# A change to a kernel

A Trainium2 kernel in raw Bass. Each change is traced through the code before it is run; then its result is given, and at the end why.

## The inputs

From the reference program:

~~~python
D_MODEL = 2048
BATCH = 1
SEQ = 256
DEPTH = 1
GRID_W = 64
CTX_LEN = 256
EPS = 1e-6
F32 = jnp.float32
SSD_D_INNER = 2048
SSD_HEADDIM = 64
SSD_HEADS = SSD_D_INNER // SSD_HEADDIM
SSD_GROUPS = 4
SSD_STATE = 128
SSD_CHUNK = 128
SSD_CONV = 5
SSD_GN = SSD_GROUPS * SSD_STATE
SSD_XBC = SSD_D_INNER + 2 * SSD_GN
HY_WIDTH = 2048
HY_ORDER = 2
HY_SHORT = 3
HY_EMB = 33
HY_BANDS = (HY_EMB - 1) // 2
HY_FILTER_HIDDEN = 64
HY_DECAY_TARGET = 1e-2
HY_FAST_DECAY_PCT = 0.3
HY_SLOW_DECAY_PCT = 1.5
N_BRANCH = 2
COL_Z = 0
COL_XBC = COL_Z + SSD_D_INNER
COL_DT = COL_XBC + SSD_XBC
COL_HY = COL_DT + 2 * SSD_HEADS
COL_GATE = COL_HY + (HY_ORDER + 1) * HY_WIDTH
IN_COLS = COL_GATE + N_BRANCH * D_MODEL
MOE_GROUPS = 4
MOE_PER_GROUP = 4
MOE_EXPERTS = MOE_GROUPS * MOE_PER_GROUP
MOE_HIDDEN = 512
MOE_TOPK = 2
kernel_name = 'hybrid_ssd_hyena_hmoe_dit_block'
~~~

The reference program's inputs, by name, type and shape:

~~~text
x: float32 [1, 256, 2048]
c: float32 [1, 2048]
ctx: float32 [1, 256, 2048]
c_ctx: float32 [2048]
ada_w: float32 [1, 2048, 12288]
ada_b: float32 [1, 12288]
norm1_g: float32 [1, 2048]
w_in: float32 [1, 2048, 15424]
ssd_conv_w: float32 [1, 5, 3072]
ssd_conv_b: float32 [1, 3072]
ssd_dt_bias: float32 [1, 2, 32]
ssd_a_log: float32 [1, 2, 32]
ssd_d: float32 [1, 32]
ssd_norm_g: float32 [1, 2048]
w_ssd_out: float32 [1, 2048, 2048]
hy_conv_w: float32 [1, 3, 6144]
hy_conv_b: float32 [1, 6144]
hy_f_w1: float32 [1, 33, 64]
hy_f_b1: float32 [1, 64]
hy_f_freq1: float32 [1, 64]
hy_f_w2: float32 [1, 64, 64]
hy_f_b2: float32 [1, 64]
hy_f_freq2: float32 [1, 64]
hy_f_w3: float32 [1, 64, 8192]
hy_bias: float32 [1, 2, 2048]
w_hy_out: float32 [1, 2048, 2048]
gate_b: float32 [1, 4096]
w_o: float32 [1, 2048, 2048]
norm2_g: float32 [1, 2048]
moe_w_rg: float32 [1, 2048, 4]
moe_b_rg: float32 [1, 4]
moe_w_re: float32 [1, 2048, 16]
moe_b_re: float32 [1, 16]
moe_w_gate: float32 [1, 16, 2048, 512]
moe_w_up: float32 [1, 16, 2048, 512]
moe_w_down: float32 [1, 16, 512, 2048]
final_g: float32 [2048]
~~~

## The kernel

This version passes the check below. Parts that the changes do not touch are left out, as marked.

~~~python
import math
from contextlib import ExitStack
import numpy as np
import concourse.bass as bass
from concourse import mybir
F32 = mybir.dt.float32
F32R = mybir.dt.float32r
ACT = mybir.ActivationFunctionType
ALU = mybir.AluOpType
AX_X = mybir.AxisListType.X
ds = bass.ds
P = 128
D = 2048
L = 256
KT = D // P
TT = L // P
GRID_W = 64
ROWS = L // GRID_W
EPS = 1e-6
HEADS, HDIM, GROUPS, STATE, CONV = 32, 64, 4, 128, 5
GH = HEADS // GROUPS
GC = GH * HDIM
XBC = D + 2 * GROUPS * STATE
# ... lines 24 to 29 left out
FILT, EMB = 64, 33
# ... lines 31 to 33 left out
RAW, HL = 8, 4
# ... lines 35 to 39 left out
VEC_ROWS = [("c", KT), ("c_ctx", KT), ("norm1_g", KT), ("ssd_conv_w", CONV * XBC // P), ("ssd_conv_b", XBC // P),
            ("hy_conv_w", HY_SHORT * 3 * KT), ("hy_conv_b", 3 * KT), ("gate_b", 2 * KT),
            ("ssd_norm_g", KT), ("ada_b", 2 * KT)]
VEC_AT, _n = {}, 0
for _name, _rows in VEC_ROWS:
    VEC_AT[_name] = _n
    _n += _rows
VEC_N = _n
VEC_SLOTS = -(-VEC_N // P)
def shape_constants():
    p, f = np.meshgrid(np.arange(P), np.arange(P), indexing="ij")
    tri = np.stack([p == f, p <= f, p >= f, p > f, p < f, p >= 0]).astype(np.float32)
# ... lines 52 to 54 left out
    feats = np.concatenate([t[:, None], np.cos(bands * w), -np.sin(bands * w)], axis=-1)
# ... lines 56 to 62 left out
    feats = np.concatenate([feats[order[n]] for n in (0, 2, 1, 3)])
# ... lines 64 to 68 left out
    at = L / 2 - 0.5 - n
# ... lines 70 to 81 left out
class Steps:
    def __init__(self, sem):
        self.sem, self.base, self.i, self.per, self.local = sem, 0, None, 0, 0
    def inc(self, ins):
        ins.then_inc(self.sem, 1)
        self.local += 1
        return self.at()
    def at(self, back=0):
        n = self.base + self.local - back
        return n if self.i is None else self.i * self.per + n
    def own(self, eng, ins):
        eng.wait_ge(self.sem, self.inc(ins))
# ... lines 94 to 98 left out
class Box:
    pass
def wview(w):
    return w.rearrange("(kt p) n -> p kt n", p=P)
class Stream:
    def __init__(self, k, sem):
        self.k, self.done = k, 0
        self.full = [sem(f"raw_full{s}") for s in range(RAW)]
        self.w_used, self.hi_ready, self.lo_ready = sem("w_used"), sem("hi_ready"), sem("lo_ready")
        self.base = 0
    def slot(self, j, a):
        return self.k.raw[:, j % RAW, :].rearrange("p (a n) -> p a n", a=a)
    def hi(self, j, a):
        return self.k.w_hi[:, j % HL, :].rearrange("p (a n) -> p a n", a=a)
    def lo(self, j, a):
        return self.k.w_lo[:, j % HL, :].rearrange("p (a n) -> p a n", a=a)
    def load(self, sp, j, src):
        sp.dma_start(self.slot(j, src.shape[1]), src).then_inc(self.full[j % RAW], 16)
    def wait_full(self, eng, i, per, j):
        eng.wait_ge(self.full[j % RAW], i * (16 * per // RAW) + 16 * (self.done // RAW + j // RAW + 1))
    def feed(self, sp, iters, per, src, used, following):
        base = self.base if used is self.lo_ready else 0
        def one(i, last):
            for j in range(per):
                if last and j + RAW >= per and following is None:
                    continue
                sp.wait_ge(used, i * per + (j + 1 + base))
# ... lines 126 to 135 left out
    def split_hi(self, act, i, per, j):
        self.wait_full(act, i, per, j)
        act.wait_ge(self.w_used, i * per + (j + 1 + self.base))
        act.activation(self.k.w_hi[:, j % HL, :], self.k.raw[:, j % RAW, :], ACT.Copy).then_inc(self.hi_ready, 1)
    def split_lo(self, dve, i, per, j):
        dve.wait_ge(self.hi_ready, i * per + (j + 1 + self.base))
        dve.tensor_tensor(self.k.w_lo[:, j % HL, :], self.k.raw[:, j % RAW, :],
                          self.k.w_hi[:, j % HL, :].bitcast(F32), ALU.subtract).then_inc(self.lo_ready, 1)
# ... lines 144 to 147 left out
def build(nc, io, consts):
    ctx = ExitStack()
    with ctx:
# ... lines 151 to 153 left out
        def place(name, shape, dt=F32, at=None):
            size = -(-4 * int(np.prod(shape[1:])) // 32) * 32
            where = addr[0] if at is None else at
            t = nc.alloc_sbuf_tensor_at(name, list(shape), dt, offset=where)
            assert where + size <= end, (name, where + size - end)
            if at is None:
                addr[0] += size
            k.where[name] = (where, where + size)
            return t
        def after(name):
            return k.where[name][1]
        def sem(name):
            return ctx.enter_context(nc.semaphore(name))
        def sems(phase, *names):
            return [sem(f"{phase}_{n}") for n in names]
        k.where = {}
        k.pool_turn = sem("pool_turn")
        k.own = Steps(sem("dve_own"))
        k.psum = [ctx.enter_context(nc.psum_tensor(f"bank{b}", [P, 512], F32)) for b in range(8)]
        k.raw = place("raw", [P, RAW, SUB])
        k.w_hi = place("w_hi", [P, HL, SUB], F32R)
        k.w_lo = place("w_lo", [P, HL, SUB], F32R)
        h_both = place("h", [P, 2, 2, KT, L], F32R)
        k.h_hi, k.h_lo = h_both[:, 0], h_both[:, 1]
# ... lines 178 to 180 left out
        k.tri = place("tri", [P, 6, P])
        k.ident, k.upper, k.lower, k.below, k.above, k.ones = (k.tri[:, n, :] for n in range(6))
        k.vcol = place("vcol", [P, VEC_SLOTS * P])
        k.modc = place("modc", [P, 2, KT, 2])
        k.cpad = place("cpad", [P, KT, 32])
        k.small = place("small", [P, 64])
        k.hmid = place("hmid", [P, L])
        free = addr[0]
        st = Stream(k, sem)
        def vec(name, tile, of=None):
# ... lines 191 to 194 left out
        def ada_src(i, j):
            return ada_w[:, j // 2:j // 2 + 1, ds(i * D + (j % 2) * SUB, SUB)]
        def ada_strips(pe, bank, j, w):
            kt = j // 2
            for n in range(2):
                strip = 2 * (j % 2) + n
                mm = pe.matmul(bank[32 * strip:32 * strip + 32, :], k.cpad[:, kt, :], w[:, 0, n * 512:(n + 1) * 512],
                               start=(kt == 0), stop=(kt == KT - 1))
            return mm
# ... lines 204 to 209 left out
        def xbc_src(i, j):
            return col_src(w_in, COL_XBC, 512, i, j)
        def z_src(i, j):
            return row_src(w_in, 0, GC, i, j)
# ... lines 214 to 414 stand in the diff
        wdt = place("wdt", [P, KT, 2 * HEADS], at=after("xbc_act"))
        pad = place("p2_pad", [P, 2, XPAD + CPAD], at=after("wdt"))
# ... lines 417 to 420 left out
        assert after("p2_acc") <= k.where["p3_dt"][0]
        halves = place("p2_halves", [P, 64], at=after("p3_bc"))
# ... lines 423 to 438 stand in the diff
                sp.dma_start(bc[:, 2:4, :], io["ssd_a_log"].rearrange("a b h -> a (b h)")[0]
                             .partition_broadcast(P).rearrange("p (b h) -> p b h", b=2)).then_inc(s.bc, 16)
                sp.dma_start(bc[:, 4, :], io["ssd_d"][0].partition_broadcast(P)).then_inc(s.bc, 16)
# ... lines 442 to 452 stand in the diff
                    for kt in range(KT):
                        pe.matmul(k.psum[5][:], wdt_s[:, kt, :], k.h_hi[:, :, kt, :], start=(kt == 0), stop=False)
                        mm = pe.matmul(k.psum[5][:], wdt_s[:, kt, :], k.h_lo[:, :, kt, :], start=False,
                                       stop=(kt == KT - 1))
                    mm.then_inc(s.dt_mm, 1)
                def step_tokens():
# ... lines 459 to 464 left out
                def decay_sums():
# ... lines 466 to 483 left out
                    whole = k.psum[7][:, 256:320].rearrange("p (d h) -> p d h", d=2)
                    for d, (first, second) in enumerate(((3, 2), (2, 3))):
# ... lines 486 to 497 stand in the diff
                                w = (st.hi(j, 4)[:, kk, c * P:(c + 1) * P], st.lo(j, 4)[:, kk, c * P:(c + 1) * P])
                                h = ((k.h_hi[:, :, kt, :], k.h_lo[:, :, kt, :]) if both else
# ... lines 500 to 506 stand in the diff
                    pe.wait_ge(s.tok_copied, i * 4 + 2 * p + 2)
                    for c in range(2):
                        for t in range(4):
                            tr = pe.transpose(k.psum[4 + 2 * p + c][:, t * P:(t + 1) * P],
# ... lines 511 to 520 stand in the diff
                pe.wait_ge(s.exps, 1)
                with pe.Fori(1, 5) as i:
                    body(i)
# ... lines 524 to 529 stand in the diff
                def copy_out(i, p, both):
                    act.wait_ge(st.w_used, i * 8 + 4 * p + 4 + HL + st.base)
                    act.wait_ge(s.conved, i * 4 + 2 * p + 2)
                    for c in range(2):
                        x = pad[:, c, 0:XPAD].rearrange("p (r n) -> p r n", r=ROWS)[:, :, 2:2 + GRID_W]
                        ins = act.activation(x, k.psum[2 * p + c][:, 0:L].rearrange("p (r n) -> p r n", r=ROWS),
                                             ACT.Copy)
                        if both:
                            ins = act.activation(pad[:, c, XPAD + 2:XPAD + 2 + L], k.psum[2 * p + c][:, L:2 * L],
                                                 ACT.Copy)
                        ins.then_inc(s.padded, 1)
                def silu(i, p, both):
# ... lines 542 to 551 left out
                def step_highs():
                    act.wait_ge(s.wdt, 16)
                    act.activation(wdt_s[:, :, 0:64], wdt[:], ACT.Copy).then_inc(s.dt_hi, 1)
                def softplus():
                    act.wait_ge(s.bc, 48)
                    act.activation(bc[:, 2:4, :], bc[:, 2:4, :], ACT.Exp).then_inc(s.act, 1)
                    act.wait_ge(s.soft, 1)
                    act.activation(u4[:, 1, :], dtr[:].rearrange("p t n -> p (t n)"), ACT.Abs).then_inc(s.act, 1)
                    act.wait_ge(s.act, 2)
                    act.activation(u4[:, 1, :], u4[:, 1, :], ACT.Exp, scale=-1.0).then_inc(s.act, 1)
                    act.wait_ge(s.soft, 2)
                    act.activation(u4[:, 2, :], u4[:, 3, :], ACT.Ln).then_inc(s.act, 1)
                def decay_exps():
                    act.wait_ge(s.rest, 1)
# ... lines 566 to 594 stand in the diff
                silu(5, 0, False)
                copy_out(5, 1, False)
# ... lines 597 to 602 stand in the diff
                def conv(i, p, both):
                    dve.wait_ge(s.padded, i * 4 + 2 * p + 6)
                    dve.wait_ge(s.silud, i * 4 + 2 * p + 2)
                    n = CH_XC if both else CH_X
                    tile = i * 4 + 2 * p
                    def w(base, c):
                        return k.vcol[:, ds(tile + (base + c), 1)]
                    for c in range(2):
                        own.inc(dve.tensor_scalar(acc[:, c, 0:n], pad[:, c, 0:n], w(VEC_AT["ssd_conv_w"], c),
                                                  w(VEC_AT["ssd_conv_b"], c), ALU.mult, ALU.add))
                    for tap in range(1, CONV):
                        for c in range(2):
                            dve.wait_ge(own.sem, own.at(1))
# ... lines 616 to 620 left out
                    dve.wait_ge(own.sem, own.at())
                    dve.sem_inc(s.conved, 2)
                def tokens(i, p):
                    for c in range(2):
                        dve.wait_ge(s.turned, i * 4 + 2 * p + c + 5)
                        dve.tensor_copy(k.xb[:, :, ds(i * 512 + (2 * p + c) * P, P)],
                                        k.psum[4 + 2 * p + c][:].rearrange("p (t n) -> p t n", t=4)
                                        ).then_inc(s.tok_copied, 1)
                def step_lows():
                    dve.wait_ge(s.dt_hi, 1)
                    dve.tensor_tensor(wdt_s[:, :, 64:P], wdt[:], wdt_s[:, :, 0:64].bitcast(F32),
                                      ALU.subtract).then_inc(s.dt_lo, 1)
                def step_copy():
                    dve.wait_ge(s.dt_mm, 1)
                    dve.tensor_copy(dtx[:], k.psum[5][:]).then_inc(s.dt_sb, 1)
                def softplus():
# ... lines 637 to 639 left out
                    flat = dt3.rearrange("p t n -> p (t n)")
# ... lines 641 to 643 left out
                    dve.sem_inc(s.soft, 1)
                    dve.wait_ge(s.act, 3)
                    own.own(dve, dve.tensor_scalar(u4[:, 3, :], u4[:, 1, :], 1.0, None, ALU.add))
                    dve.sem_inc(s.soft, 1)
# ... lines 648 to 661 left out
                    dve.sem_inc(s.dts, 1)
                def decay_rest():
# ... lines 664 to 667 left out
                        in1=u4[:, 0, 0:64].unsqueeze(1).to_broadcast([P, 2, 64]), op0=ALU.mult, op1=ALU.add))
# ... lines 669 to 700 stand in the diff
        k.y = place("y", [P, TT, D], at=ch)
# ... lines 702 to 706 left out
        hi0, lo0 = k.where["w_hi"][0], k.where["w_lo"][0]
# ... lines 708 to 721 left out
        (s.ada_used, s.ada_row, s.ada_dma, s.ada_sum, s.ada_free, s.staged, s.cb, s.xw, s.states, s.hin, s.yoff, s.spans, s.spans_b,
         s.between, s.dec, s.mix, s.ydiag, s.ydone) = sems(
            "p3", "ada_used", "ada_row", "ada_dma", "ada_sum", "ada_free", "staged", "cb", "xw", "states", "hin", "yoff", "spans",
            "spans_b", "between", "dec", "mix", "ydiag", "ydone")
        ada_b = io["ada_b"][0:1, 2 * D:]
        ada_rows = nc.dram_tensor("ada_rows", (1, 4 * D), F32, kind="Internal").ap()
        k.ada_rows = ada_rows[0]
        with nc.Block() as block:
            @block.sync
            def _(sp):
                st.feed(sp, GROUPS, 32, lambda i, j: ada_src(i + 2, j), s.ada_used, lambda j: z_src(0, j))
            @block.gpsimd
            def _(pool):
                pool.memset(brow[:], 0.0).then_inc(s.ada_sum, 1)
                pool.wait_ge(s.ada_sum, 1)
                pool.sem_inc(s.ada_free, 1)
                with pool.Fori(0, GROUPS) as g:
# ... lines 739 to 744 left out
                    pool.sem_inc(k.pool_turn, 1)
# ... lines 746 to 748 left out
                    pool.sem_inc(s.ada_free, 1)
            @block.tensor
            def _(pe):
                with pe.Fori(0, GROUPS) as g:
                    def ada(part):
                        if part == 0:
                            pe.wait_ge(s.ada_row, g + 1)
                        for j in range(4 * part, 4 * part + 4):
                            st.wait_full(pe, g, 32, j)
                            ada_strips(pe, k.psum[0], j, st.slot(j, 1)).then_inc(s.ada_used, 1)
# ... lines 759 to 779 left out
                    def between(z):
# ... lines 781 to 788 left out
                        mm.then_inc(s.between, 1)
# ... lines 790 to 811 left out
            def _(act):
                act.sem_inc(s.ada_row, 1)
                with act.Fori(0, GROUPS) as g:
                    act.wait_ge(s.ydone, g + 1)
                    act.activation(bgt[:], k.xbc_act[:, ds(g, 1), 0:L].rearrange("p a n -> p (a n)"), ACT.Copy)
                    act.activation(cgt[:], k.ct[:, ds(g, 1), :].rearrange("p a n -> p (a n)"),
                                   ACT.Copy).then_inc(s.staged, 1)
                    def spans_b(z):
                        if z >= 2:
                            act.wait_ge(s.between, g * 4 + z - 1)
                        for h in range(4):
                            col = 4 * (z % 2) + h + HEADS
                            ins = act.activation(spans[z % 2][:, 1, h, :], k.above, ACT.Copy,
                                                 scale=adr[:, z // 2, ds(g * GH + col, 1)])
# ... lines 826 to 844 left out
            def _(dve):
# ... lines 846 to 936 left out
        (z.gate, z.yz, z.sq, z.ms, z.root, z.scaled, z.turned, z.full, z.hi, z.lo, z.sig, z.kept, z.kept0) = sems(
            "p4", "gate", "yz", "sq", "ms", "root", "scaled", "turned", "full", "hi", "lo", "sig", "kept", "kept0")
        def gate_out_src(half, w_out):
            def src(i, j):
# ... lines 941 to 995 left out
            def _(sp):
                st.feed(sp, 1, 192, branch_src, st.lo_ready, lambda j: hyo_src(0, j))
# ... lines 998 to 1509 left out
        LIGHT = MG - 1
# ... lines 1511 to 1518 left out
        pick = place("pick", [P, TT, LIGHT * P], at=gt1_at)
# ... lines 1520 to 1532 left out
        first = nc.alloc_sbuf_tensor_at("first", [P, MG], mybir.dt.int32, offset=after("halves8"))
# ... lines 1534 to 1548 left out
        (s.gated, s.merged, s.in_b, s.in_c, s.in_g, s.hi9, s.lo9, s.read, s.xd) = sems(
            "p7", "gated", "merged", "in_b", "in_c", "in_g", "hi9", "lo9", "read", "xd")
# ... lines 1551 to 1925 left out
                def silu(e):
                    act.wait_ge(st.w_used, gate_slab(e, 7) + 1 + HL + st.base)
                    if e:
                        act.wait_ge(s.hidt, e)
                    for t in range(tiles_of(e)):
                        ins = act.activation(sg[:, t, :], k.psum[t][:], ACT.Copy if little(e) else ACT.Silu)
                    ins.then_inc(s.silud, 1)
# ... lines 1933 to 2347 left out
    arrays, io, consts = {}, {}, {}
# ... lines 2349 to 2353 left out
        io[name] = nc.dram_tensor("in_" + name, a.shape, F32, kind="ExternalInput").ap()
    for name, a in shape_constants().items():
        arrays["table_" + name] = a
        consts[name] = nc.dram_tensor("table_" + name, a.shape, F32, kind="ExternalInput").ap()
# ... lines 2358 to 2361 left out
~~~

## The check

Each version is built for the chip and then run in the instruction-level simulator with its race detector on. The run must end, and the outputs must be finite and agree with the reference within bounds. A version can fail by a data race, a semaphore race, a deadlock, NaN or inf, wrong values, a read of memory that it has not written, or a refusal by the build. The simulator fills memory that was never written with NaN and refuses most reads of bytes that still belong to an earlier tile.

## Change 1, to the kernel above

~~~diff
--- before.py
+++ after.py
@@ -214,201 +214,19 @@
         toks = place("p1_toks", [P, 4, D], at=free)
         mrow = place("p1_mrow", [P, 2, 512], at=after("p1_toks"))
         rows = place("p1_rows", [P, VEC_SLOTS, P], at=after("p1_mrow"))
-        junk = place("p1_junk", [P, D], at=k.where["h_lo"][0])
+        junk = place("p1_junk", [P, D], at=k.where["h_hi"][0])
         feats = place("p1_feats", [EMB, 2 * L], at=after("p1_rows"))
         fw1 = place("p1_fw1", [EMB, FILT], at=after("p1_feats"))
         fw2 = place("p1_fw2", [P, FILT], at=after("p1_fw1"))
         fvec = place("p1_fvec", [P, 4], at=after("p1_fw2"))
         farg = place("p1_farg", [P, 2, L], at=after("p1_fvec"))
         full = place("p1_full", [P, 4, 512], at=k.where["p1_toks"][0])
-        xt = place("p1_xt", [P, KT, 2 * L], at=k.where["w_hi"][0])
-        assert after("p1_xt") <= after("w_lo")
-        s = Box()
-        (s.in_rows, s.in_c, s.in_tok, s.in_small, s.colT, s.cols, s.cact, s.raw_used, s.mrow, s.mT, s.mod, s.act, s.h1mm, s.h1arg, s.hm, s.tokT, s.xt, s.fulls, s.hi, s.lo, s.norm) = sems(
+        xt = place("p1_xt", [P, 2, KT, L], at=k.where["h_lo"][0])
+        f = Box()
+        (f.in_rows, f.in_c, f.in_tok, f.in_small, f.colT, f.cols, f.cact, f.raw_used, f.mrow, f.mT, f.mod, f.act, f.h1mm, f.h1arg, f.hm, f.tokT, f.xt, f.fulls, f.hi, f.lo, f.norm) = sems(
             "p1", "in_rows", "in_c", "in_tok", "in_small", "colT", "cols", "cact", "raw_used", "mrow", "mT", "mod", "act",
             "h1mm", "h1arg", "hm", "tokT", "xt", "fulls", "hi", "lo", "norm")
         ROT = 1.5 * 2.0 ** 23
-        with nc.Block() as block:
-            @block.sync
-            def _(sp):
-                sp.dma_start(k.tri[:], consts["tri"]).then_inc(s.in_c, 16)
-                for name, n in VEC_ROWS:
-                    a = io[name][0] if io[name].ndim > 1 else io[name]
-                    flat = a if a.ndim == 1 else (
-                        a.rearrange("a n -> (a n)"))
-                    src = flat[0:n * P].rearrange("(r m) -> r m", m=P)
-                    r = 0
-                    while r < n:
-                        g = VEC_AT[name] + r
-                        m = min(n - r, P - g % P)
-                        sp.dma_start(rows[g % P:g % P + m, g // P, :], src[r:r + m, :]
-                                     ).then_inc(s.in_c if name in ("c", "c_ctx") else s.in_rows, 16)
-                        r += m
-                    if name == "c_ctx":
-                        for j in range(RAW):
-                            st.load(sp, j, ada_src(0, j))
-                st.feed(sp, 2, 32, ada_src, s.raw_used, lambda j: xbc_src(0, j))
-            n_rows_dma = sum((VEC_AT[n] + m - 1) // P - VEC_AT[n] // P + 1 for n, m in VEC_ROWS[2:])
-            @block.gpsimd
-            def _(pool):
-                pool.dma_start(toks[:, 0:TT, :], io["x"][0].rearrange("(t p) d -> p t d", p=P)).then_inc(s.in_tok, 16)
-                pool.dma_start(toks[:, TT:2 * TT, :],
-                               io["ctx"][0].rearrange("(t p) d -> p t d", p=P)).then_inc(s.in_tok, 16)
-                pool.dma_start(feats[:], consts["feats"]).then_inc(s.in_small, 16)
-                pool.dma_start(fw1[:], io["hy_f_w1"][0]).then_inc(s.in_small, 16)
-                for half in range(2):
-                    rows_ = slice(half * FILT, (half + 1) * FILT)
-                    pool.dma_start(fw2[rows_, :], io["hy_f_w2"][0]).then_inc(s.in_small, 16)
-                    for n, name in enumerate(["hy_f_b1", "hy_f_freq1", "hy_f_b2", "hy_f_freq2"]):
-                        pool.dma_start(fvec[rows_, n:n + 1],
-                                       io[name].rearrange("a m -> m a")).then_inc(s.in_small, 16)
-            @block.tensor
-            def _(pe):
-                pe.wait_ge(s.in_c, 48)
-                pe.transpose(k.psum[4][:, 0:2 * KT], rows[0:2 * KT, 0, :], k.tri[0:2 * KT, 0, 0:2 * KT]).then_inc(s.colT, 1)
-                pe.wait_ge(s.cact, 1)
-                def ada(i, slabs):
-                    for j in slabs:
-                        st.wait_full(pe, i, 32, j)
-                        ada_strips(pe, k.psum[i], j, st.slot(j, 1)).then_inc(s.raw_used, 1)
-                def columns(i):
-                    pe.wait_ge(s.mrow, i + 1)
-                    out = k.psum[7][:, i * 32:(i + 1) * 32].rearrange("p (b v n) -> p b v n", b=4, v=2)
-                    pick = k.ident.rearrange("p (n m) -> p m n", m=32)[:, 0:2, :]
-                    for b in range(4):
-                        mm = pe.matmul(out[:, b, :, :], mrow[:, i, b * P:(b + 1) * P], pick, start=True, stop=True)
-                    mm.then_inc(s.mT, 1)
-                def tokens(kt):
-                    if kt == 0:
-                        pe.wait_ge(s.norm, 4)
-                    if kt >= 2:
-                        pe.wait_ge(s.xt, kt - 1)
-                    for t in range(4):
-                        tr = pe.transpose(k.psum[2 + kt % 2][:, t * P:(t + 1) * P],
-                                          toks[:, t, kt * P:(kt + 1) * P], k.ident)
-                    tr.then_inc(s.tokT, 1)
-                ada(0, range(16))
-                pe.wait_ge(s.in_rows, 16 * n_rows_dma)
-                for g in range(VEC_SLOTS):
-                    m = min(P, VEC_N - g * P)
-                    pe.transpose(k.psum[4][:, g * P:g * P + m], rows[0:m, g, :],
-                                 k.tri[0:m, 0, 0:m]).then_inc(s.colT, 1)
-                pe.wait_ge(s.in_small, 16 * 12)
-                for half in range(2):
-                    mm = pe.matmul(k.psum[5][half * FILT:(half + 1) * FILT, 0:L], fw1[:],
-                                   feats[:, half * L:(half + 1) * L], start=True, stop=True)
-                mm.then_inc(s.h1mm, 1)
-                ada(0, range(16, 32))
-                pe.wait_ge(s.hm, 1)
-                for half in range(2):
-                    rows_ = slice(half * FILT, (half + 1) * FILT)
-                    mm = pe.matmul(k.psum[6][rows_, 0:L], fw2[rows_, :], k.hmid[rows_, :], start=True, stop=True)
-                mm.then_inc(s.h1mm, 1)
-                for kt in range(KT):
-                    ada(1, range(2 * kt, 2 * kt + 2))
-                    tokens(kt)
-                    if kt == 7:
-                        columns(0)
-                columns(1)
-            @block.scalar
-            def _(act):
-                own = Steps(s.act)
-                act.wait_ge(s.cols, 2)
-                act.activation(k.cpad[:, :, 0:2].rearrange("p kt v -> p v kt"),
-                               k.vcol[:, VEC_AT["c"]:VEC_AT["c"] + 2 * KT].rearrange("p (v kt) -> p v kt", v=2),
-                               ACT.Silu).then_inc(s.cact, 1)
-                act.wait_ge(s.in_tok, 32)
-                for t in range(4):
-                    if t:
-                        act.wait_ge(own.sem, own.at())
-                    own.inc(act.activation(junk[:], toks[:, t, :], ACT.Square,
-                                           accum_out=k.small[:, t:t + 1]))
-                act.wait_ge(s.norm, 1)
-                act.activation(k.small[:, 8:12], k.small[:, 4:8], ACT.Sqrt).then_inc(s.norm, 1)
-                act.wait_ge(s.h1arg, 1)
-                act.activation(k.hmid[:], farg[:, 0, :], ACT.Sin).then_inc(s.hm, 1)
-                act.wait_ge(s.h1arg, 2)
-                act.activation(k.hmid[:], farg[:, 0, :], ACT.Sin).then_inc(s.hm, 1)
-                for kt in range(KT):
-                    act.wait_ge(s.tokT, kt + 1)
-                    act.activation(xt[:, kt, :], k.psum[2 + kt % 2][:], ACT.Copy).then_inc(s.xt, 1)
-                act.wait_ge(s.mod, 4)
-                act.wait_ge(s.xt, KT)
-                for kt in range(KT):
-                    for v in range(2):
-                        ins = act.activation(k.h_hi[:, v, kt, :], xt[:, kt, v * L:(v + 1) * L], ACT.Identity,
-                                             bias=k.modc[:, 0, kt, v:v + 1], scale=k.modc[:, 1, kt, v:v + 1])
-                    ins.then_inc(s.hi, 1)
-            @block.vector
-            def _(dve):
-                own = k.own
-                dve.memset(k.cpad[:], 0.0).then_inc(s.cols, 1)
-                dve.wait_ge(s.colT, 1)
-                dve.tensor_copy(k.vcol[:, 0:2 * KT], k.psum[4][:, 0:2 * KT]).then_inc(s.cols, 1)
-                def mod_rows(i):
-                    dve.wait_ge(s.raw_used, i * 32 + 32)
-                    dve.tensor_copy(mrow[:, i, :], k.psum[i][:]).then_inc(s.mrow, 1)
-                def sine_argument(bank, b, freq):
-                    own.own(dve, dve.tensor_scalar(farg[:, 0, :], bank[:, 0:L], fvec[:, b:b + 1],
-                                                   fvec[:, freq:freq + 1], ALU.add, ALU.mult))
-                    own.own(dve, dve.tensor_scalar(farg[:, 1, :], farg[:, 0, :], 1.0 / (2 * math.pi), None, ALU.mult))
-                    own.own(dve, dve.tensor_scalar(farg[:, 1, :], farg[:, 1, :], ROT, None, ALU.add))
-                    own.own(dve, dve.tensor_scalar(farg[:, 1, :], farg[:, 1, :], -ROT, None, ALU.add))
-                    own.own(dve, dve.scalar_tensor_tensor(out=farg[:, 0, :], in0=farg[:, 1, :], scalar=-6.28125,
-                                                          in1=farg[:, 0, :], op0=ALU.mult, op1=ALU.add))
-                    own.own(dve, dve.scalar_tensor_tensor(out=farg[:, 0, :], in0=farg[:, 1, :],
-                                                          scalar=-(2 * math.pi - 6.28125),
-                                                          in1=farg[:, 0, :], op0=ALU.mult, op1=ALU.add))
-                    own.own(dve, dve.tensor_scalar(farg[:, 0, :], farg[:, 0, :], math.pi, -math.pi, ALU.min, ALU.max))
-                    dve.sem_inc(s.h1arg, 1)
-                dve.wait_ge(s.act, 4)
-                dve.tensor_scalar(k.small[:, 4:8], k.small[:, 0:4], 1.0 / D, EPS, ALU.mult,
-                                  ALU.add).then_inc(s.norm, 1)
-                dve.wait_ge(s.norm, 2)
-                own.own(dve, dve.reciprocal(k.small[:, 12:16], k.small[:, 8:12]))
-                for t in range(4):
-                    ins = dve.tensor_scalar(toks[:, t, :], toks[:, t, :], k.small[:, 12 + t:13 + t], None, ALU.mult)
-                    own.own(dve, ins)
-                dve.sem_inc(s.norm, 2)
-                dve.wait_ge(s.colT, 1 + VEC_SLOTS)
-                dve.wait_ge(s.cact, 1)
-                dve.tensor_copy(k.vcol[:, 0:VEC_N], k.psum[4][:, 0:VEC_N]).then_inc(s.cols, 1)
-                dve.wait_ge(s.h1mm, 1)
-                sine_argument(k.psum[5], 0, 1)
-                dve.wait_ge(s.h1mm, 2)
-                sine_argument(k.psum[6], 2, 3)
-                mod_rows(0)
-                mod_rows(1)
-                dve.wait_ge(s.mT, 2)
-                m = k.psum[7][:, 0:4 * KT].rearrange("p (h b v n) -> p h v n b", h=2, b=4, v=2)
-                bias = k.vcol[:, VEC_AT["ada_b"]:VEC_AT["ada_b"] + 2 * KT].rearrange("p (h n b) -> p h n b", h=2, b=4)
-                for v in range(2):
-                    dve.tensor_tensor(k.modc[:, :, :, v].rearrange("p h (n b) -> p h n b", b=4), m[:, :, v, :, :], bias,
-                                      ALU.add).then_inc(s.mod, 1)
-                dve.wait_ge(s.mod, 2)
-                gain = k.vcol[:, VEC_AT["norm1_g"]:VEC_AT["norm1_g"] + KT]
-                for v in range(2):
-                    dve.scalar_tensor_tensor(out=k.modc[:, 1, :, v], in0=k.modc[:, 1, :, v], scalar=1.0,
-                                             in1=gain, op0=ALU.add, op1=ALU.mult).then_inc(s.mod, 1)
-                dve.wait_ge(s.mod, 4)
-                dve.wait_ge(s.cols, 3)
-                dve.wait_ge(s.xt, KT)
-                def modulated(kt):
-                    if kt >= 4:
-                        dve.wait_ge(s.lo, kt - 3)
-                    for v in range(2):
-                        dve.tensor_scalar(full[:, kt % 4, v * L:(v + 1) * L], xt[:, kt, v * L:(v + 1) * L],
-                                          k.modc[:, 1, kt, v:v + 1], k.modc[:, 0, kt, v:v + 1],
-                                          ALU.mult, ALU.add).then_inc(s.fulls, 1)
-                modulated(0)
-                for kt in range(KT):
-                    if kt + 1 < KT:
-                        modulated(kt + 1)
-                    dve.wait_ge(s.fulls, 2 * kt + 2)
-                    dve.wait_ge(s.hi, kt + 1)
-                    dve.tensor_tensor(k.h_lo[:, :, kt, :], full[:, kt % 4, :].rearrange("p (v n) -> p v n", v=2),
-                                      k.h_hi[:, :, kt, :].bitcast(F32), ALU.subtract).then_inc(s.lo, 1)
-        st.done += 64
         k.xb = place("xb", [P, 4, XB], at=free)
         k.ct = place("ct", [P, GROUPS, L], at=after("xb"))
         k.xbc_act = place("xbc_act", [P, 4, 512], at=after("ct"))
@@ -423,16 +241,36 @@
         dtx = place("p2_dtx", [P, 512], at=k.where["wdt"][0])
         ex = place("p3_ex", [P, 8, 64], at=after("p2_dtx"))
         u4 = place("p2_u", [P, 4, 256], at=k.where["ct"][0])
-        wdt_s = place("p2_wdt_s", [P, KT, P], F32R, at=free + 4 * 512)
+        wdt_s = place("p2_wdt_s", [P, KT, P], F32R, at=free + 8192)
         s = Box()
         (s.padded, s.conved, s.silud, s.turned, s.tok_copied, s.zeroed,
          s.wdt, s.bc, s.dt_hi, s.dt_lo, s.dt_mm, s.dt_sb, s.dt_tok, s.soft, s.act, s.dts, s.sums, s.rest,
          s.exps) = sems(
             "p2", "padded", "conved", "silud", "turned", "tok_copied", "zeroed", "wdt", "bc", "dt_hi", "dt_lo", "dt_mm",
             "dt_sb", "dt_tok", "soft", "act", "dts", "sums", "rest", "exps")
+        n_rows_dma = sum((VEC_AT[n] + m - 1) // P - VEC_AT[n] // P + 1 for n, m in VEC_ROWS[2:])
         with nc.Block() as block:
             @block.sync
             def _(sp):
+                st.done = 0
+                sp.dma_start(k.tri[:], consts["tri"]).then_inc(f.in_c, 16)
+                for name, n in VEC_ROWS:
+                    a = io[name][0] if io[name].ndim > 1 else io[name]
+                    flat = a if a.ndim == 1 else (
+                        a.rearrange("a n -> (a n)"))
+                    src = flat[0:n * P].rearrange("(r m) -> r m", m=P)
+                    r = 0
+                    while r < n:
+                        g = VEC_AT[name] + r
+                        m = min(n - r, P - g % P)
+                        sp.dma_start(rows[g % P:g % P + m, g // P, :], src[r:r + m, :]
+                                     ).then_inc(f.in_c if name in ("c", "c_ctx") else f.in_rows, 16)
+                        r += m
+                    if name == "c_ctx":
+                        for j in range(RAW):
+                            st.load(sp, j, ada_src(0, j))
+                st.feed(sp, 2, 32, ada_src, f.raw_used, lambda j: xbc_src(0, j))
+                st.done = 64
                 sp.dma_start(wdt[:], w_in[:, :, COL_DT:COL_HY]).then_inc(s.wdt, 16)
                 sp.dma_start(bc[:, 0:2, :], io["ssd_dt_bias"].rearrange("a b h -> a (b h)")[0]
                              .partition_broadcast(P).rearrange("p (b h) -> p b h", b=2)).then_inc(s.bc, 16)
@@ -442,11 +280,73 @@
                 st.feed(sp, 6, 8, xbc_src, st.lo_ready, lambda j: ada_src(2, j))
             @block.gpsimd
             def _(pool):
+                st.done = 0
+                pool.dma_start(toks[:, 0:TT, :], io["x"][0].rearrange("(t p) d -> p t d", p=P)).then_inc(f.in_tok, 16)
+                pool.dma_start(toks[:, TT:2 * TT, :],
+                               io["ctx"][0].rearrange("(t p) d -> p t d", p=P)).then_inc(f.in_tok, 16)
+                pool.dma_start(feats[:], consts["feats"]).then_inc(f.in_small, 16)
+                pool.dma_start(fw1[:], io["hy_f_w1"][0]).then_inc(f.in_small, 16)
+                for half in range(2):
+                    rows_ = slice(half * FILT, (half + 1) * FILT)
+                    pool.dma_start(fw2[rows_, :], io["hy_f_w2"][0]).then_inc(f.in_small, 16)
+                    for n, name in enumerate(["hy_f_b1", "hy_f_freq1", "hy_f_b2", "hy_f_freq2"]):
+                        pool.dma_start(fvec[rows_, n:n + 1],
+                                       io[name].rearrange("a m -> m a")).then_inc(f.in_small, 16)
+                st.done = 64
                 pool.memset(pad[:], 0.0).then_inc(s.zeroed, 1)
+                pool.wait_ge(f.in_c, 48)
                 pool.tensor_tensor(halves[:], k.ident[:, 0:64], k.ident[:, 64:P], ALU.add).then_inc(s.zeroed, 1)
             @block.tensor
             def _(pe):
+                st.done = 0
                 pe.sem_inc(st.w_used, HL)
+                pe.wait_ge(f.in_c, 48)
+                pe.transpose(k.psum[4][:, 0:2 * KT], rows[0:2 * KT, 0, :], k.tri[0:2 * KT, 0, 0:2 * KT]).then_inc(f.colT, 1)
+                pe.wait_ge(f.cact, 1)
+                def ada(i, slabs):
+                    for j in slabs:
+                        st.wait_full(pe, i, 32, j)
+                        ada_strips(pe, k.psum[i], j, st.slot(j, 1)).then_inc(f.raw_used, 1)
+                def columns(i):
+                    pe.wait_ge(f.mrow, i + 1)
+                    out = k.psum[7][:, i * 32:(i + 1) * 32].rearrange("p (b v n) -> p b v n", b=4, v=2)
+                    pick = k.ident.rearrange("p (n m) -> p m n", m=32)[:, 0:2, :]
+                    for b in range(4):
+                        mm = pe.matmul(out[:, b, :, :], mrow[:, i, b * P:(b + 1) * P], pick, start=True, stop=True)
+                    mm.then_inc(f.mT, 1)
+                def tokens(kt):
+                    if kt == 0:
+                        pe.wait_ge(f.norm, 4)
+                    if kt >= 2:
+                        pe.wait_ge(f.xt, kt - 1)
+                    for t in range(4):
+                        tr = pe.transpose(k.psum[2 + kt % 2][:, t * P:(t + 1) * P],
+                                          toks[:, t, kt * P:(kt + 1) * P], k.ident)
+                    tr.then_inc(f.tokT, 1)
+                ada(0, range(16))
+                pe.wait_ge(f.in_rows, 16 * n_rows_dma)
+                for g in range(VEC_SLOTS):
+                    m = min(P, VEC_N - g * P)
+                    pe.transpose(k.psum[4][:, g * P:g * P + m], rows[0:m, g, :],
+                                 k.tri[0:m, 0, 0:m]).then_inc(f.colT, 1)
+                pe.wait_ge(f.in_small, 16 * 12)
+                for half in range(2):
+                    mm = pe.matmul(k.psum[5][half * FILT:(half + 1) * FILT, 0:L], fw1[:],
+                                   feats[:, half * L:(half + 1) * L], start=True, stop=True)
+                mm.then_inc(f.h1mm, 1)
+                ada(0, range(16, 32))
+                pe.wait_ge(f.hm, 1)
+                for half in range(2):
+                    rows_ = slice(half * FILT, (half + 1) * FILT)
+                    mm = pe.matmul(k.psum[6][rows_, 0:L], fw2[rows_, :], k.hmid[rows_, :], start=True, stop=True)
+                mm.then_inc(f.h1mm, 1)
+                for kt in range(KT):
+                    ada(1, range(2 * kt, 2 * kt + 2))
+                    tokens(kt)
+                    if kt == 7:
+                        columns(0)
+                columns(1)
+                st.done = 64
                 pe.sem_inc(s.turned, 4)
                 def steps():
                     pe.wait_ge(s.dt_lo, 1)
@@ -486,12 +386,14 @@
                         pe.matmul(whole[:, d, :], k.ones, a[:, first, d, :], start=True, stop=False)
                         mm = pe.matmul(whole[:, d, :], k.ones, a[:, second, d, :], start=False, stop=True)
                     mm.then_inc(s.sums, 1)
-                def project(i, p, both, between=()):
+                def project(i, p, both, between, first):
                     pe.wait_ge(s.padded, i * 4 + 2 * p + 2)
                     n = 512 if both else L
                     for q in range(4):
                         j = 4 * p + q
                         pe.wait_ge(st.lo_ready, i * 8 + j + 1 + st.base)
+                        if first and p == 0:
+                            pe.wait_ge(f.lo, 4 * q + 4)
                         for c in range(2):
                             for kk in range(4):
                                 kt = 4 * q + kk
@@ -500,7 +402,7 @@
                                      (k.h_hi[:, 0, kt, :], k.h_lo[:, 0, kt, :]))
                                 mm = mm3(pe, k.psum[2 * p + c][:, 0:n], w, h, kt == 0, kt == KT - 1)
                         mm.then_inc(st.w_used, 1)
-                        if q < len(between):
+                        if q in between:
                             between[q]()
                 def turn(i, p):
                     pe.wait_ge(s.silud, i * 4 + 2 * p + 4)
@@ -511,10 +413,10 @@
                                               k.xbc_act[:, 2 * p + c, t * P:(t + 1) * P], k.ident)
                         tr.then_inc(s.turned, 1)
                 def body(i, first=False, last=False):
-                    project(i, 0, not last, (steps, step_tokens) if first else ())
+                    project(i, 0, not last, {3: steps} if first else {}, first)
                     if not first:
                         turn(i - 1, 1)
-                    project(i, 1, not last, (decay_sums,) if first else ())
+                    project(i, 1, not last, {0: step_tokens, 2: decay_sums} if first else {}, first)
                     if not last:
                         turn(i, 0)
                 body(0, first=True)
@@ -524,6 +426,38 @@
                 body(5, last=True)
             @block.scalar
             def _(act):
+                st.done = 0
+                own = Steps(f.act)
+                act.wait_ge(f.cols, 2)
+                act.activation(k.cpad[:, :, 0:2].rearrange("p kt v -> p v kt"),
+                               k.vcol[:, VEC_AT["c"]:VEC_AT["c"] + 2 * KT].rearrange("p (v kt) -> p v kt", v=2),
+                               ACT.Silu).then_inc(f.cact, 1)
+                act.wait_ge(f.in_tok, 32)
+                for t in range(4):
+                    if t:
+                        act.wait_ge(own.sem, own.at())
+                    own.inc(act.activation(junk[:], toks[:, t, :], ACT.Square,
+                                           accum_out=k.small[:, t:t + 1]))
+                act.wait_ge(f.norm, 1)
+                act.activation(k.small[:, 8:12], k.small[:, 4:8], ACT.Sqrt).then_inc(f.norm, 1)
+                act.wait_ge(f.h1arg, 1)
+                act.activation(k.hmid[:], farg[:, 0, :], ACT.Sin).then_inc(f.hm, 1)
+                act.wait_ge(f.h1arg, 2)
+                act.activation(k.hmid[:], farg[:, 0, :], ACT.Sin).then_inc(f.hm, 1)
+                for kt in range(KT):
+                    act.wait_ge(f.tokT, kt + 1)
+                    act.activation(xt[:, :, kt, :], k.psum[2 + kt % 2][:].rearrange("p (v n) -> p v n", v=2),
+                                   ACT.Copy).then_inc(f.xt, 1)
+                act.wait_ge(f.mod, 4)
+                act.wait_ge(f.xt, KT)
+                for kt in range(KT):
+                    for v in range(2):
+                        ins = act.activation(k.h_hi[:, v, kt, :], xt[:, v, kt, :], ACT.Identity,
+                                             bias=k.modc[:, 0, kt, v:v + 1], scale=k.modc[:, 1, kt, v:v + 1])
+                    ins.then_inc(f.hi, 1)
+                    if kt % 4 == 0:
+                        st.split_hi(act, 0, 8, kt // 4)
+                st.done = 64
                 act.sem_inc(s.padded, 4)
                 act.sem_inc(s.silud, 2)
                 act.wait_ge(s.zeroed, 1)
@@ -566,29 +500,28 @@
                     for a, b in ((0, 4), (6, 8)):
                         act.activation(ex[:, a:b, :].rearrange("p n h -> p (n h)"), k.psum[6][:, a * 64:b * 64], ACT.Exp)
                     act.activation(ex[:, 4:6, :], ex[:, 4:6, :], ACT.Exp).then_inc(s.exps, 1)
-                def body(i, first=False, last=False):
+                def first_body():
+                    step_highs()
+                    for j in (4, 5, 6):
+                        st.split_hi(act, 0, 8, j)
+                    copy_out(0, 0, True)
+                    softplus()
+                    st.split_hi(act, 0, 8, 7)
+                    decay_exps()
+                def body(i, last=False):
                     st.split_hi(act, i, 8, 0)
-                    if not first:
-                        silu(i - 1, 0, True)
+                    silu(i - 1, 0, True)
                     for j in (1, 2):
                         st.split_hi(act, i, 8, j)
-                        if first and j == 1:
-                            step_highs()
-                    if not first:
-                        copy_out(i - 1, 1, True)
+                    copy_out(i - 1, 1, True)
                     for j in (3, 4):
                         st.split_hi(act, i, 8, j)
-                    if not first:
-                        silu(i - 1, 1, True)
-                    st.split_hi(act, i, 8, 5)
-                    if first:
-                        softplus()
-                    st.split_hi(act, i, 8, 6)
+                    silu(i - 1, 1, True)
+                    for j in (5, 6):
+                        st.split_hi(act, i, 8, j)
                     copy_out(i, 0, not last)
                     st.split_hi(act, i, 8, 7)
-                    if first:
-                        decay_exps()
-                body(0, first=True)
+                first_body()
                 with act.Fori(1, 5) as i:
                     body(i)
                 body(5, last=True)
@@ -597,6 +530,77 @@
                 silu(5, 1, False)
             @block.vector
             def _(dve):
+                st.done = 0
+                own = k.own
+                dve.memset(k.cpad[:], 0.0).then_inc(f.cols, 1)
+                dve.wait_ge(f.colT, 1)
+                dve.tensor_copy(k.vcol[:, 0:2 * KT], k.psum[4][:, 0:2 * KT]).then_inc(f.cols, 1)
+                def mod_rows(i):
+                    dve.wait_ge(f.raw_used, i * 32 + 32)
+                    dve.tensor_copy(mrow[:, i, :], k.psum[i][:]).then_inc(f.mrow, 1)
+                def sine_argument(bank, b, freq):
+                    own.own(dve, dve.tensor_scalar(farg[:, 0, :], bank[:, 0:L], fvec[:, b:b + 1],
+                                                   fvec[:, freq:freq + 1], ALU.add, ALU.mult))
+                    own.own(dve, dve.tensor_scalar(farg[:, 1, :], farg[:, 0, :], 1.0 / (2 * math.pi), None, ALU.mult))
+                    own.own(dve, dve.tensor_scalar(farg[:, 1, :], farg[:, 1, :], ROT, None, ALU.add))
+                    own.own(dve, dve.tensor_scalar(farg[:, 1, :], farg[:, 1, :], -ROT, None, ALU.add))
+                    own.own(dve, dve.scalar_tensor_tensor(out=farg[:, 0, :], in0=farg[:, 1, :], scalar=-6.28125,
+                                                          in1=farg[:, 0, :], op0=ALU.mult, op1=ALU.add))
+                    own.own(dve, dve.scalar_tensor_tensor(out=farg[:, 0, :], in0=farg[:, 1, :],
+                                                          scalar=-(2 * math.pi - 6.28125),
+                                                          in1=farg[:, 0, :], op0=ALU.mult, op1=ALU.add))
+                    own.own(dve, dve.tensor_scalar(farg[:, 0, :], farg[:, 0, :], math.pi, -math.pi, ALU.min, ALU.max))
+                    dve.sem_inc(f.h1arg, 1)
+                dve.wait_ge(f.act, 4)
+                dve.tensor_scalar(k.small[:, 4:8], k.small[:, 0:4], 1.0 / D, EPS, ALU.mult,
+                                  ALU.add).then_inc(f.norm, 1)
+                dve.wait_ge(f.norm, 2)
+                own.own(dve, dve.reciprocal(k.small[:, 12:16], k.small[:, 8:12]))
+                for t in range(4):
+                    ins = dve.tensor_scalar(toks[:, t, :], toks[:, t, :], k.small[:, 12 + t:13 + t], None, ALU.mult)
+                    own.own(dve, ins)
+                dve.sem_inc(f.norm, 2)
+                dve.wait_ge(f.colT, 1 + VEC_SLOTS)
+                dve.wait_ge(f.cact, 1)
+                dve.tensor_copy(k.vcol[:, 0:VEC_N], k.psum[4][:, 0:VEC_N]).then_inc(f.cols, 1)
+                dve.wait_ge(f.h1mm, 1)
+                sine_argument(k.psum[5], 0, 1)
+                dve.wait_ge(f.h1mm, 2)
+                sine_argument(k.psum[6], 2, 3)
+                mod_rows(0)
+                mod_rows(1)
+                dve.wait_ge(f.mT, 2)
+                m = k.psum[7][:, 0:4 * KT].rearrange("p (h b v n) -> p h v n b", h=2, b=4, v=2)
+                bias = k.vcol[:, VEC_AT["ada_b"]:VEC_AT["ada_b"] + 2 * KT].rearrange("p (h n b) -> p h n b", h=2, b=4)
+                for v in range(2):
+                    dve.tensor_tensor(k.modc[:, :, :, v].rearrange("p h (n b) -> p h n b", b=4), m[:, :, v, :, :], bias,
+                                      ALU.add).then_inc(f.mod, 1)
+                dve.wait_ge(f.mod, 2)
+                gain = k.vcol[:, VEC_AT["norm1_g"]:VEC_AT["norm1_g"] + KT]
+                for v in range(2):
+                    dve.scalar_tensor_tensor(out=k.modc[:, 1, :, v], in0=k.modc[:, 1, :, v], scalar=1.0,
+                                             in1=gain, op0=ALU.add, op1=ALU.mult).then_inc(f.mod, 1)
+                dve.wait_ge(f.mod, 4)
+                dve.wait_ge(f.cols, 3)
+                dve.wait_ge(f.xt, KT)
+                def modulated(kt):
+                    if kt >= 4:
+                        dve.wait_ge(f.lo, kt - 3)
+                    for v in range(2):
+                        dve.tensor_scalar(full[:, kt % 4, v * L:(v + 1) * L], xt[:, v, kt, :],
+                                          k.modc[:, 1, kt, v:v + 1], k.modc[:, 0, kt, v:v + 1],
+                                          ALU.mult, ALU.add).then_inc(f.fulls, 1)
+                modulated(0)
+                for kt in range(KT):
+                    if kt + 1 < KT:
+                        modulated(kt + 1)
+                    dve.wait_ge(f.fulls, 2 * kt + 2)
+                    dve.wait_ge(f.hi, kt + 1)
+                    dve.tensor_tensor(k.h_lo[:, :, kt, :], full[:, kt % 4, :].rearrange("p (v n) -> p v n", v=2),
+                                      k.h_hi[:, :, kt, :].bitcast(F32), ALU.subtract).then_inc(f.lo, 1)
+                    if kt % 4 == 3:
+                        st.split_lo(dve, 0, 8, kt // 4)
+                st.done = 64
                 own = k.own
                 dve.sem_inc(s.conved, 2)
                 dve.sem_inc(s.tok_copied, 4)
@@ -669,32 +673,33 @@
                     dve.tensor_scalar(ex[:, 4:6, :], ex[:, 4:6, :], 0.0, None, ALU.min).then_inc(s.rest, 1)
                     dve.wait_ge(s.exps, 1)
                     own.own(dve, dve.tensor_tensor(ex[:, 2:6, :], ex[:, 2:6, :], dtr[:], ALU.mult))
-                def body(i, first=False, last=False):
+                def first_body():
+                    step_lows()
+                    st.split_lo(dve, 0, 8, 4)
+                    step_copy()
+                    for j in (5, 6):
+                        st.split_lo(dve, 0, 8, j)
+                    softplus()
+                    st.split_lo(dve, 0, 8, 7)
+                    conv(0, 0, True)
+                    decay_rest()
+                def body(i, last=False):
                     for j in range(4):
                         st.split_lo(dve, i, 8, j)
-                        if first and j == 1:
-                            step_lows()
-                    if not first:
-                        tokens(i - 1, 0)
-                        conv(i - 1, 1, True)
-                    else:
-                        step_copy()
+                    tokens(i - 1, 0)
+                    conv(i - 1, 1, True)
                     for j in range(4, 8):
                         st.split_lo(dve, i, 8, j)
-                        if first and j == 5:
-                            softplus()
-                    if not first:
-                        tokens(i - 1, 1)
+                    tokens(i - 1, 1)
                     conv(i, 0, not last)
-                    if first:
-                        decay_rest()
-                body(0, first=True)
+                first_body()
                 with dve.Fori(1, 5) as i:
                     own.enter(i, 20, 1)
                     body(i)
                     own.leave(5)
                 body(5, last=True)
                 conv(5, 1, False)
+        st.done = 64
         st.done += 48
         st.base += 48
         ch, cl = k.where["h_hi"][0] + 4 * KT * L, k.where["h_lo"][0] + 4 * KT * L
~~~

### Trace

1. Hunks in order.
- Hunk 1: `junk` moves from `h_lo` to `h_hi`. `xt` moves from `w_hi` to `h_lo`, shape [P,2,KT,L]. The phase-1 semaphores become `f.*`. The phase-1 Block is removed, and its end barrier with it.
- Hunk 2: `wdt_s` moves to `free + 8192`. The phase-1 sync code goes in front of the `wdt`/`bc` loads.
- Hunk 3: the phase-1 pool and PE code is prepended. `halves` gains `wait_ge(f.in_c, 48)`. `pe.sem_inc(st.w_used, HL)` now comes first.
- Hunks 4–6: `project` gains `wait_ge(f.lo, 4q+4)`. `steps` moves to q=3 of p=0; `step_tokens` and `decay_sums` move to q=0 and q=2 of p=1.
- Hunks 7–8: the ACT phase-1 code, with `split_hi` 0..3 inside the `h_hi` loop; a new `first_body`.
- Hunks 9–10: the DVE phase-1 code, with `split_lo` 0..3 inside the `h_lo` loop; a new `first_body`; `st.done = 64`.

2. What the removed Block ordered. Every phase-2 access came after every phase-1 compute access. Without the barrier, each phase-2 instruction that has no wait of its own starts early. These are the `wdt` and `bc` DMAs on SP, `pool.memset(pad)` and `halves` on Pool, and the first raw-slot reads.

3. Phase-1 layout from `free`. `toks` takes 4·2048·4 = 32768 bytes, 0..32768. `mrow` takes 4096, to 36864. `rows` takes VEC_SLOTS·512. VEC_N includes 16+16+16+120+24+3·48+48+32+16+32 = 464, so VEC_SLOTS = 4, which agrees with bank 4's 512 columns. `rows` ends at 38912. `feats` takes 2048, to 40960. `fw1` ends at 41216, `fw2` at 41472, `fvec` at 41504, `farg` at 43552.

4. Phase-2 layout from `free`. XB is left out. The printed write `k.xb[:, :, ds(i*512 + (2p+c)*P, P)]` runs up to `tokens(4, 1)`, that is 4·512+512 = 2560 columns, so XB ≥ 2560. `xb` covers at least 40960 bytes. `ct` takes 4096, ending at or past 45056. `xbc_act` takes 8192, ending at or past 53248. `wdt` and `pad` start at or past 53248. Do the early `wdt` DMA or the `pad` memset hit phase-1 data? 53248 > 43552, so both are clear. `bc` is placed in lines left out, and `halves` after it; the assert puts `p3_dt` above `p2_acc`, and the rest is not printed.

5. `halves` reads `k.ident`. The value 48 counts `tri`, `c` and `c_ctx`, three DMAs and the only ones on `f.in_c`. The new wait orders the read.

6. `junk` on `h_hi`. ACT writes `junk`, the first 8192 bytes, four times, each waiting on `f.act`. `h_hi` is written later on ACT, after `f.norm`≥1, which DVE gives after `f.act`≥4. That chain orders it.

7. `xt` aliasing `h_lo`. Both are [P,2,KT,L], element for element, 32768 bytes. The write `h_lo[:, :, kt]` overwrites `xt[:, :, kt]`. The readers of that slice are `modulated(kt)`, covered by `f.fulls ≥ 2kt+2`, and the two ACT Identity ops, covered by `f.hi ≥ kt+1`. The increment sits on the second op, and the Trainium skill, PSUM — Partial Sum Buffer, gives the ScalarE queue as strict FIFO. `modulated(kt+1)` reads a different slice. PE reads under the name `h_lo` after `f.lo ≥ 4q+4`, so DVE has written those bytes under that name. Values stay right.

8. Raw slots. In the ACT phase-1 part `st.done = 0` while `st.split_hi(act, 0, 8, kt // 4)` is traced. `wait_full` computes `i*(16*per//RAW) + 16*(done//RAW + j//RAW + 1)`. With i=0, j=0..3 and done=0 this is 16·(0+0+1) = 16. In the passing code this call ran after `st.done += 64`, giving 16·(8+0+1) = 144.

9. What `full[j]` counts. Slot j receives 64/8 = 8 ada slabs, reaching 128. The xbc slab from `following`, `xbc_src(0, j)`, is the ninth, reaching 144. The value 16 is met by the very first ada load. So `split_hi(0..3)` holds no wait for the xbc DMA. The calls in `first_body` are traced after `st.done = 64` and wait for 144 correctly; only j = 0..3 are affected.

10. Is the DMA ordered some other way? `feed` issues the refill of slot j after `wait_ge(used, i*per + j+1)`, so slots 0..3 are refilled after `f.raw_used` reaches 57..60. Before the read ACT waits on `f.mod ≥ 4` and `f.xt ≥ 16`. These trace back to `mod_rows(1)`, `raw_used ≥ 64` and PE. That shows PE finished with the ada slabs. It says nothing of the completion of the xbc load. The second wait in `split_hi`, `w_used ≥ j+1+base`, is met by the early `sem_inc(st.w_used, HL)`. By the Trainium skill, DMA: Bandwidth & Descriptors, only the full semaphore increment tells that a DMA's data has landed. No instruction waits for 144 on `full[0..3]` before these reads, since PE's `wait_full` tops out at 64+16·4 = 128. ACT's read of `raw[:, 0, :]` and the DMA write into it are therefore unordered on every schedule. `split_lo` inherits the gap, because it waits only on `hi_ready`.

11. Could this show first as a semaphore fault? A wait of 16 on `full[0]` is met by the first load alone, and later loads into that slot are gated by `raw_used`. The wait is stale but unambiguous. In time the DMA has probably landed, so values may be right, but the order is missing.

12. Deadlock check of the interleave. `split_hi` 0..3 come at kt = 0, 4, 8, 12 and never block. `split_lo(j)` at kt = 4j+3 needs `hi_ready ≥ j+1`, given at kt = 4j. PE `project(0,0)` needs `padded ≥ 2`, given after ACT phase 1. In `first_body`, `split_hi(4..6)` need `w_used ≥ 5..7`, that is q = 0..2 of p=0. `steps` needs `dt_lo`, and `step_lows` follows `step_highs`, which only waits on `s.wdt`. `split_hi(7)` follows `softplus`, which needs `step_tokens` at q=0 of p=1; that needs only slab 4. `decay_sums` at q=2 needs slab 6 and DVE `softplus`, which precedes `split_lo(7)`. No cycle forms in the printed lines.

13. `wdt_s` at `free+8192`..16384 overlaps `toks[:, 1]` and `full` ends at 8192. `step_highs` follows ACT's `f.tokT ≥ 16` wait, so all token transposes are done. `full` is left untouched by it.

14. PSUM reuse. Banks 0–1 are written by `project` after `f.lo ≥ 4`, downstream of `mod_rows`. Bank 5 is read by `sine_argument` long before `dt_lo`. Both are chained.

15. Weighing. No earlier fault appears in phase 1. The missing wait in steps 8–10 holds on every schedule and is met at the first `split_hi`, before any phase-2 matmul. The forecast is a data race on `raw` slot 0 between the xbc load and ACT's copy into `w_hi`.

Verdict before the run: it fails with a data race (chance of passing: 4 in 100).

### Result

The version failed with a data race.

~~~text
RaceCondition: Single-core race (core 0)
READ(raw_49) without proper synchronization with prior op WRITE(raw_49) that updates raw_full0 to 144, but this READ only waited on raw_full0 >= 128. The prior op is SDMA packets on HWDGE queue of SP (qSPDynamicHW) engines 0,1,2,3,4,5,6,7,8,9,10,11,12,13,14,15 (#77 on engine 0).
Prior Instruction I-228 :  SP DMACopy wait:S[p1_raw_used]>=57 out=[dt.float32@raw_49_set:[[8192, 128], [256, 4], [1, 256]]] in=[dt.float32@in_w_in_set+2048:[[15424, 128], [1974272, 4], [1, 256]]] queue=qSPDynamicHW mode=Copy oob_is_err=True cce_op=AluOpType.bypass single_packet=False ant_dge_precooked=True  update:S[raw_full0]+=16
Current Instruction I-1466 : ACT Activation wait:S[w_used]>=1 out=[dt.float32r@w_hi_50_set:[[4096, 128], [1, 1024]]] in=[dt.float32@raw_49_set:[[8192, 128], [1, 1024]], 0, 1, 0] func=ActivationFunctionType.Copy  update:S[hi_ready]++1
~~~

## Trying a fix

Steps 8 to 10 found it. `st.done = 0` makes `split_hi(0..3)` wait for 16; raw_full0 >= 128 in the message is inherited through PE's last wait, while I-228 raises it to 144. The repair must trace these calls with `st.done = 64`; phase-1 PE waits must keep 0.

~~~diff
--- before.py
+++ after.py
@@ -451,4 +451,5 @@
                 act.wait_ge(f.mod, 4)
                 act.wait_ge(f.xt, KT)
+                st.done = 64
                 for kt in range(KT):
                     for v in range(2):
@@ -458,5 +459,4 @@
                     if kt % 4 == 0:
                         st.split_hi(act, 0, 8, kt // 4)
-                st.done = 64
                 act.sem_inc(s.padded, 4)
                 act.sem_inc(s.silud, 2)
~~~

All four early copies now wait for 144, so each read of `raw` follows its xbc load, and `split_lo` inherits that order through `hi_ready`. SP issues those loads after `f.raw_used` 57 to 60, which needs nothing from the blocked ACT loop, so no cycle appears. The remaining risk is a second fault behind this one, in an early `bc` load or in a placement left out. That weighs less than the closed order. Chance of passing: 82 in 100.

The patched version passed the check.

The run confirms that tracing the four early copies with `st.done = 64` cures the race in the simulator; the patched version was not run on a chip. It adds no more order than the reads need, and the merge and the interleaving stay. The two hunks are one move of the assignment and were tested only together. The forecast's doubt about the `bc` load and the placements rested on left-out lines.

## Why change 1 failed

The rule comes from the Trainium skill, DMA: Bandwidth & Descriptors: only the full completion increment shows that the data has landed. In the passing kernel `st.done += 64` stood between the two blocks, so every phase-2 `wait_full` was traced with the ada slabs counted. A chip is exposed too: a late load leaves ada weights in `w_hi`.

The trace in hindsight. Steps 8 to 10 decided it, and they hold. Step 6 is false in one detail, "four times, each waiting on `f.act`": the wait stands under `if t:`, so only the last three writes of `junk` wait on `f.act`, and the first follows `act.wait_ge(f.in_tok, 32)`. The conclusion of step 6 stands. Step 2 is loose in its list of instructions that have no wait of their own: `halves` has the new `pool.wait_ge(f.in_c, 48)`, as steps 1 and 5 say, and the first raw-slot reads have the two waits of `split_hi`, of which the one on `full` is too low. Step 4 bounded XB from a printed write, but left open the places of `bc` and `halves`, which rest on lines left out; step 12 rested partly on the unprinted waits of `step_tokens`, `decay_sums` and DVE `softplus`. The patched version, which differs only in the `st.done` lines, passed, which settles these doubts for the simulator only.

To carry over. When blocks are merged and a Python counter such as `st.done` is reset while tracing, recompute the wait value of every helper call that moved, and compare it with 16 times the number of DMAs into that slot up to and including the one whose data is read.
